# A change to a kernel

A Trainium2 kernel in raw Bass. Each change is traced through the code before it is run; then its result is given, and at the end why.

## The inputs

From the reference program:

~~~python
D_MODEL = 1024
BATCH = 1
SEQ = 256
DEPTH = 1
DEC_BATCH = 8
DEC_SEQ = 8
PAST_LEN = 2048
PAGE_SIZE = 128
MIX_WIDTH = D_MODEL
RET_WIDTH = MIX_WIDTH // 2
RET_HEADS = 4
RET_HEAD_DIM = RET_WIDTH // RET_HEADS
MLSTM_WIDTH = MIX_WIDTH - RET_WIDTH
MLSTM_HEADS = 4
MLSTM_HEAD_DIM = MLSTM_WIDTH // MLSTM_HEADS
CONV_WIDTH = 4
CHUNK = 128
ROPE_BASE = 10000.0
N_EXPERTS = 32
TOP_K = 4
D_FF = D_MODEL
SWIGLU_LIMIT = 7.0
SWIGLU_ALPHA = 1.702
EXPERT_BLOCK = 128
N_MOD = 6
EPS = 1e-6
PROJ_SIZES = (RET_WIDTH, RET_WIDTH, RET_WIDTH, RET_WIDTH, 2 * MLSTM_WIDTH, MLSTM_WIDTH, MLSTM_WIDTH, MLSTM_HEADS, MLSTM_HEADS)
PROJ_COLS = sum(PROJ_SIZES)
kernel_name = 'hybrid_retention_mlstm_moe_step'
_drawn_inputs = setup_inputs
def setup_inputs(seed: int = 0) -> dict:
    key = jax.random.key(seed)
    ks = iter(jax.random.split(key, 32))
    f32 = jnp.float32
    def nrm(shape, scale):
        return jax.random.normal(next(ks), shape, f32) * scale
    return {
        'x_prompt': nrm((BATCH, SEQ, D_MODEL), 1.0),
        'x_sample': nrm((DEC_BATCH, DEC_SEQ, D_MODEL), 1.0),
        'c_prompt': nrm((BATCH, D_MODEL), 1.0),
        'c_sample': nrm((DEC_BATCH, D_MODEL), 1.0),
        'state_ret': nrm((DEPTH, DEC_BATCH, RET_HEADS, RET_HEAD_DIM, RET_HEAD_DIM), 0.5),
        'state_mlstm_c': nrm((DEPTH, DEC_BATCH, MLSTM_HEADS, MLSTM_HEAD_DIM, MLSTM_HEAD_DIM), 0.5),
        'state_mlstm_n': nrm((DEPTH, DEC_BATCH, MLSTM_HEADS, MLSTM_HEAD_DIM), 0.5),
        'state_mlstm_m': nrm((DEPTH, DEC_BATCH, MLSTM_HEADS), 1.0),
        'state_conv': nrm((DEPTH, DEC_BATCH, CONV_WIDTH - 1, 2 * MLSTM_WIDTH), 1.0),
        'w_mod': nrm((DEPTH, D_MODEL, N_MOD * D_MODEL), 0.5 * D_MODEL ** -0.5),
        'b_mod': nrm((DEPTH, N_MOD * D_MODEL), 0.02),
        'g_mix': 1.0 + nrm((DEPTH, D_MODEL), 0.02),
        'g_ffn': 1.0 + nrm((DEPTH, D_MODEL), 0.02),
        'w_in': nrm((DEPTH, D_MODEL, PROJ_COLS), D_MODEL ** -0.5),
        'b_igate': nrm((DEPTH, MLSTM_HEADS), 0.1),
        'b_fgate': jnp.linspace(3.0, 6.0, MLSTM_HEADS, dtype=f32)[None, :] + nrm((DEPTH, MLSTM_HEADS), 0.1),
        'w_conv': nrm((DEPTH, CONV_WIDTH, 2 * MLSTM_WIDTH), CONV_WIDTH ** -0.5),
        'b_conv': nrm((DEPTH, 2 * MLSTM_WIDTH), 0.02),
        'g_ret': 1.0 + nrm((DEPTH, RET_HEADS, RET_HEAD_DIM), 0.02),
        'g_mlstm': 1.0 + nrm((DEPTH, MLSTM_HEADS, MLSTM_HEAD_DIM), 0.02),
        'w_out': nrm((DEPTH, MIX_WIDTH, D_MODEL), MIX_WIDTH ** -0.5),
        'w_router': nrm((DEPTH, D_MODEL, N_EXPERTS), D_MODEL ** -0.5),
        'b_router': nrm((DEPTH, N_EXPERTS), 0.01),
        'w_up': nrm((DEPTH, N_EXPERTS, D_MODEL, 2 * D_FF), D_MODEL ** -0.5),
        'b_up': nrm((DEPTH, N_EXPERTS, 2 * D_FF), 0.02),
        'w_down': nrm((DEPTH, N_EXPERTS, D_FF, D_MODEL), D_FF ** -0.5),
        'b_down': nrm((DEPTH, N_EXPERTS, D_MODEL), 0.02),
        'g_final': 1.0 + nrm((D_MODEL,), 0.02),
    }
def setup_inputs(seed=0):
    import zlib
    import numpy as np
    out = dict(_drawn_inputs(seed))
    spreads = {}
    factors = {'g_ffn': 3.414,
     'g_ret': 7.69,
     'g_mlstm': 8.0,
     'b_router': 5.831,
     'b_up': 8.0,
     'b_down': 33.583,
     'g_final': 9.349}
    for name, (base, spread) in spreads.items():
        noise = np.random.default_rng([zlib.crc32(name.encode()), seed]).standard_normal(out[name].shape)
        drawn = base * np.exp(spread * noise) if base else spread * noise
        out[name] = __import__('jax').numpy.asarray(drawn.astype(out[name].dtype))
    for name, factor in factors.items():
        out[name] = (out[name] * factor).astype(out[name].dtype)
    return out
~~~

## The kernel

This version passes the check below. Parts that the changes do not touch are left out, as marked.

~~~python
import numpy as np
import concourse.bass as bass
from concourse import mybir
from contextlib import ExitStack
D = 1024
KD = D // 128
SEQ, NSEQ, TS = 256, 8, 8
NTOK = SEQ + NSEQ * TS
NT = 3
ROWS = [128, 128, 64]
H = 4
HD = 128
# ... lines 13 to 54 left out
    t["slots"] = np.tile(np.arange(1, ROUNDS * 128 + 1, dtype=f), (128, 1))
# ... lines 56 to 64 left out
def build(nc, a):
# ... lines 66 to 71 left out
    with ctx:
        WORDS = 53200
        mem = ctx.enter_context(nc.sbuf_tensor("mem", [128, WORDS], F32))
# ... lines 75 to 127 left out
        nT = at(take(64), 2, 32)
        wg_off = take(KD * 8)
        wg = at(wg_off, KD, 8)
        ones_bf = at_bf(wg_off, 128)
        wr = at(take(KD * NE), KD, NE)
        selS_off = take(4 * 64)
        selS = at(selS_off, 4, 64); bsel_down = at_bf(selS_off, 128)
        pos = at(take(NT * 33), NT, 33)
        gate = at(take(NT * 33), NT, 33)
        route = at_bf(take(NT * NE // 2), NT, NE)
        brout = at(take(NE), NE)
        counts = at(take(35), 35)
        counts_i = mem[:, cursor[0]:cursor[0] + 35].bitcast(I32)
        take(35)
        hr = at(take(4), 4)
        mv2 = at(take(8), H, 2)
        top8 = at(take(24), NT, 8)
        idx8 = mem[:, cursor[0]:cursor[0] + 24].bitcast(U32).rearrange("p (t k) -> p t k", t=NT)
        take(24)
        idxf = at(take(24), NT, 8)
        nmax = at(take(4), 4)
        logit = at(take(96), NT, 32)
        pexp = at(take(96), NT, 32)
        ss = at(take(12), 12)
        halves = at(take(4), 4)
        rs = at(take(8), 8)
        B0 = cursor[0]
        o = B0
        hT = at(o, KD, NTOK)
        comb = at(o + 1280, 2, H, HD + 1)
        xg = at(o, KD, 128)
        Pg = at(o + 1024, NT, 128); G = at(o + 1408, NTOK)
        o += KD * NTOK
        modr = at(o, 12, 128)
        yd = at(o, 2, 512)
        gateA_p = at(o, D); gateA_s = at(o + D, 512)
        o += 1536
        modT = at(o, 48, 9); o += 432
        rk = at(o, NT, 512); rv = at(o + 1536, NT, 512); yfin = at(o, NT, D); prow = at(o + 1536, D)
        acc = yfin; o += 3072
        mo = at(o, NT, 512); rg = at(o + 1536, NT, 512); xin = at(o, NT, D)
        h2p = at_bf(o, 3, NT, D); o += 3072
        rq = at(o, NT, 512); crow = at(o, D)
        brow_late = at(o + 1024, 512); modr_late = at(o, 4, 128); nrm = at(o + 512, H, 128); o += 1536
        gateF_p = at(o, D); gateF_s = at(o + D, D)
        xpp = at(o, KD, 3 + SEQ); xps = at(o + KD * (3 + SEQ), KD, NSEQ, 3 + TS)
        o += KD * (3 + SEQ) + KD * NSEQ * (3 + TS)
        o5 = o
        qkT = at(o, KD, NTOK); o += KD * NTOK
        rT = at(o, KD, NTOK); xnT = rT; o += KD * NTOK
        x2 = at(o5, NT, D)
        lgT = at(o5 + 6144, NTOK)
        bias = at(o5 + 3072, 768)
        bias_parts = at_bf(o5 + 3840, 3, 768)
        gt_ = at(o5 + 3072, 2, 512); sg = at(o5 + 4096, 2, 512); li = at(o5 + 5120, 2, 512)
        actT = at(o5 + 6144, KD, 128); bparts = at_bf(o5 + 7168, 3 * D)
        gfin = li; yd_gated = sg; yd_last_gated = gt_
        yd_last = at(2 * SLOT, 2, 512); G_last = at(2 * SLOT + D, NTOK)
        assert o5 + 7168 + 1536 <= WORDS, o5 + 8704
        vaug = at(o, NT, H, HD + 1); o += NT * H * (HD + 1)
        Wm = at(o, NT, H, 128); o += 1536
        tmpA = at(o, H, 128); o += 512
        assert o <= WORDS, o
        o = 4 * SLOT
        S0_near = at(o, 2, NSEQ, HD + 1); brow = at(o, 512)
        o += 2 * NSEQ * (HD + 1)
        QM = at(o, 2, NSEQ, 72); QMF = at(o, 2, 576); o += 1152
        vmask0 = at(o, 2, 4, HD); convrow = at(o, D); lgTm = at(o, NTOK); o += 1024
        Cst = at(o, 2, H, HD + 1); gst = at(o, 4, 128); o += 2 * H * (HD + 1)
        sT = at(o, H, 128); cbuf = at(o, KD, 27); o += 512
        tmpB = at(o, H, 128); o += 512
        km = at(o, NT, 512); o += 1536
        gtok = at(o, NT, 8); o += 24
        nrow = at(o, 128); o += 128
        mlS = at(o, H, NSEQ); o += 32
        assert o <= 6 * SLOT, o
        def vmask(i):
            return vmask0[:, i % 2]
        def S0(i):
            return S0_near[:, i] if i < 2 else at(2 * SLOT + (i - 2) * NSEQ * (HD + 1), NSEQ, HD + 1)
# ... lines 208 to 213 stand in the diff
        def tmpA_v(n):
            return tmpA.rearrange("p h j -> p (h j)")[0:n, 0:H * n]
        sems = {}
        def S(name):
            if name not in sems:
                sems[name] = ctx.enter_context(nc.semaphore(name))
            return sems[name]
        loaded = [S(f"slot{c}_loaded") for c in range(4)]
        used = [S(f"slot{c}_used") for c in range(4)]
        UP, DOWN = 4, 4
        PIECES = UP + DOWN
        piece_in = [S(f"piece{c}_in") for c in range(PIECES)]
        piece_done = [S(f"piece{c}_done") for c in range(PIECES)]
        def up_slot(c, *shape):
            return at(c * SLOT, *shape)
        def down_slot(c, *shape):
            return at(4 * SLOT + c * SLOT // 2, *shape)
        def last_slot(c, *shape):
            return at(c * SLOT // 2, *shape)
        def dealt(k):
            return slice(256 * (k // 2) + k % 2, 256 * (k // 2) + 256, 2)
        def by_size(eng, count, f):
            if count is None:
                f(SIZES[3])
                return
            with eng.If(count <= SIZES[1]):
                with eng.If(count <= SIZES[0]):
                    f(SIZES[0])
                with eng.Else():
                    f(SIZES[1])
                eng.nop()
            with eng.Else():
                with eng.If(count <= SIZES[2]):
                    f(SIZES[2])
                with eng.Else():
                    f(SIZES[3])
                eng.nop()
        def flat(bank0, n):
            return psum[:, bank0:bank0 + -(-n // 512), :].rearrange("p b n -> p (b n)")[:, 0:n]
        def rows_of(t):
            return flat(2 if t < 2 else 6, D)
        def chained(eng, name):
            n = [0]
            def step(ins):
                n[0] += 1
                ins.then_inc(S(name), 1)
                eng.wait_ge(S(name), n[0])
            return step
        COL = {"rq": 0, "rk": 512, "rv": 1024, "rg": 1536, "mqk0": 2048, "mqk1": 2560, "mv": 3072, "mo": 3584}
        CH = (["mod0", "mod1", "mod2", "mod3", "mqk0", "mod4", "mqk1", "mod5", "rq", "mod10", "rk", "mod11",
               "mv", "rv", "rg", "mo", "mod6", "mod7", "mod8", "mod9", "out0", "out1"])
        NCH = len(CH)
        USES = [len(range(c, NCH, 4)) for c in range(4)]
        def chunk_source(name):
            if name.startswith("mod"):
                return a["mod_chunks"][int(name[3:])]
            if name.startswith("out"):
                return a["out_chunks"][int(name[3:])]
            return a["in_chunks"][COL[name] // 512]
        BANKS = 6
        OUTS = ["c", "mod0"] + [f"xnT{k}" for k in range(4)] + ["mod1"] + [f"xnT{k}" for k in range(4, KD)]
        OUTS += ["par", "nstate", "mod2", "modT0", "modT1", "mod3", "modT2", "modT3"]
        for n in range(4, 16):
            c = CH[n]
            if c.startswith("mod"):
                OUTS.append(c)
            elif c.startswith("mqk"):
                OUTS += [f"{c}_{m}" for m in range(4)]
                if c == "mqk1":
                    OUTS += ["gates", "gatesT"]
            else:
                OUTS += [f"{c}_{t}" for t in range(NT)]
                if c == "mv":
                    OUTS += [f"km{t}" for t in range(NT)] + ["conv0", "conv1"]
                if c == "rv":
                    OUTS += [f"rT{h}" for h in range(2 * H)]
                if c == "rg":
                    OUTS += ["gateA_s"]
        Q = {n: q for q, n in enumerate(OUTS)}
        NQ = len(OUTS)
# ... lines 294 to 301 left out
        def _(sp):
# ... lines 303 to 388 left out
            with sp.If(most > BIG_BLOCK):
# ... lines 390 to 396 left out
            with sp.Else():
# ... lines 398 to 405 left out
        def _(pe):
# ... lines 407 to 512 left out
            for n in range(4, 16):
# ... lines 514 to 520 left out
                if name.startswith("mqk"):
                    for m in range(4):
# ... lines 523 to 529 left out
                        if m == 3:
                            last.then_inc(used[n % 4], 1)
                            pe.wait_ge(used[n % 4], n // 4 + 1)
                            pe.nop().then_inc(S("projected"), 1)
                        else:
                            last.then_inc(S("projected"), 1)
                else:
                    for t in range(NT):
# ... lines 538 to 552 left out
                        if t == 2:
                            last.then_inc(used[n % 4], 1)
                            pe.wait_ge(used[n % 4], n // 4 + 1)
                            pe.nop().then_inc(S("projected"), 1)
# ... lines 557 to 792 left out
            pe.nop().then_inc(used[0], 1)
            out_product(2, 1)
            pe.wait_ge(S("outproj"), 6)
            pe.nop().then_inc(used[1], 1)
# ... lines 797 to 819 left out
            def gather(i, count, turned):
# ... lines 821 to 829 left out
                if turned is not None:
                    pe.wait_ge(S("actT_ready"), turned)
                if count is None:
                    products(128)
                    return
                with pe.If(count <= 64):
                    products(64)
                with pe.Else():
                    products(128)
            def up_products(slots, weights):
                if slots in (32, 96):
                    w = weights.rearrange("p (l n) -> p l n", l=2)
                    return [(psum[32 * q:32 * q + 32, g, :], slice(32 * g, 32 * g + 32), w[:, :, 256 * q:256 * q + 256])
                            for g in range(slots // 32) for q in range(4)]
                if slots == 64:
                    return [(psum[64 * q:64 * q + 64, lin, :], slice(0, 64),
                             weights[:, D * lin + 512 * q:D * lin + 512 * q + 512])
                            for lin in range(2) for q in range(2)]
                return [(psum[:, b, :], slice(0, 128), weights[:, 512 * b:512 * b + 512]) for b in range(4)]
            def up(ig, it, slots):
                pe.wait_ge(S("xg_ready"), ig + 1)
                for c in range(UP):
                    pe.wait_ge(piece_in[c], 16 * (it + 1))
                    for h in range(2):
                        for out, cols, moving in up_products(slots, up_slot(c, 2, 2 * D)[:, h, :]):
                            last = pe.matmul(out, xg[:, 2 * c + h, cols], moving, start=(c + h == 0), stop=False)
                    last.then_inc(piece_done[c], 1)
                pe.wait_ge(S("bsel_ready"), it + 1)
                for out, cols, moving in up_products(slots, bparts[:, 0:2 * D]):
                    last = pe.matmul(out, bsel[:, cols], moving, start=False, stop=True)
                last.then_inc(S("up_done"), 1)
            def turn_activations(it, slots):
                pe.wait_ge(S("act_ready"), it + 1)
                for j in range(KD * slots // 128):
                    last = pe.transpose(flat(4, D)[:, 128 * j:128 * j + 128],
                                        gt_.rearrange("p u (w i h) -> p u w h i", w=2, h=2)[:, j // 4, j // 2 % 2, j % 2, :],
                                        ident)
                last.then_inc(S("act_turned"), 1)
            def down(it, slots, end):
                home, place = (0, last_slot) if end else (UP, down_slot)
                tiles = 1 if slots == 96 else 128 // slots
                pieces = KD // tiles
                pe.wait_ge(S("actT_ready"), it + 2)
                pe.wait_ge(S("bsel_down_ready"), it + 1)
                for u in range(2):
                    pe.matmul(psum[0:slots, 6 + u, :], bsel_down[:, 0:slots],
                              bparts[:, 2 * D + 512 * u:2 * D + 512 * u + 512], start=True, stop=False)
                last = [None] * DOWN
                for j in range(pieces):
                    for u in range(2):
                        for q in range(tiles):
                            piece = q * pieces + j
                            c = piece // 2
                            if slots == 96:
                                turned = actT.rearrange("p j s -> p (j s)")[:, 0:8 * slots] \
                                    .rearrange("p (j s) -> p j s", j=KD)[:, piece, :]
                            else:
                                turned = actT[:, j, slots * q:slots * q + slots]
                            if last[c] is None:
                                if end:
                                    pe.wait_ge(S(f"last{c}_in"), 16)
                                else:
                                    pe.wait_ge(piece_in[UP + c], 16 * (it + 1))
                            last[c] = pe.matmul(psum[slots * q:slots * q + slots, 6 + u, :], turned,
                                                place(c, 2, D)[:, piece % 2, 512 * u:512 * u + 512],
                                                start=(j == 0 and q > 0), stop=(j == pieces - 1))
                for c in range(DOWN):
                    last[c].then_inc(piece_done[home + c], 1)
            def scatter(it, t):
                for u in range(2):
                    out = psum[:, (2, 0)[t] + u, :] if t < 2 else psum[64 * u:64 * u + 64, 3, :]
                    last = pe.matmul(out, G[:, tok(t)], yd[:, u, :], start=True, stop=True)
                last.then_inc(S("scattered"), 1)
            def turn_weights(n, bank):
                pe.wait_ge(S("Pg_ready"), n + 1)
                for t in range(NT):
                    rows = ROWS[t]
                    last = pe.transpose(psum[:, bank, tok(t)], Pg[0:rows, t, :], ident[0:rows, 0:rows])
                last.then_inc(S("Pg_turned"), 1)
            def expert(r, e, it, count, count_before, count_next):
                ig = r * (NE + 1) + e
                by_size(pe, count, lambda slots: up(ig, it, slots))
                gather(ig + 1, count_next, it + 1)
                pe.wait_ge(S("G_ready"), it + 1)
# ... lines 914 to 926 stand in the diff
                    with pe.If(e > 0):
                        by_size(pe, count_before, lambda slots: down(it - 1, slots, False))
                    with pe.Else():
                        pe.nop()
                pe.wait_ge(S("G_ready"), it + 2)
                pe.wait_ge(S("added"), 3 * it + 3 + CLEARED)
            def last_expert(its, count):
                turn_weights(its, 1)
                pe.wait_ge(S("y_copied"), its + 1)
                by_size(pe, count, lambda slots: down(its - 1, slots, True))
                pe.wait_ge(S("G_ready"), its + 1)
                for u in range(2):
                    pe.matmul(psum[64 * u:64 * u + 64, 0, :], G[:, tok(2)], yd[:, u, :], start=True, stop=False)
                pe.wait_ge(S("y_gated"), 2)
                for t in range(2):
                    for u in range(2):
                        pe.matmul(psum[:, 2 + 2 * t + u, :], G[:, tok(t)], yd_gated[:, u, :], start=True, stop=False)
                pe.wait_ge(S("G_ready"), its + 2)
                for u in range(2):
                    pe.wait_ge(S("y_copied"), its + 2 + u)
                    last = pe.matmul(psum[64 * u:64 * u + 64, 0, :], G_last[:, tok(2)], yd_last[:, u, :], start=False, stop=True)
                last.then_inc(S("last_scattered"), 1)
                pe.wait_ge(S("y_gated"), 4)
                for t in range(2):
                    for u in range(2):
                        last = pe.matmul(psum[:, 2 + 2 * t + u, :], G_last[:, tok(t)], yd_last_gated[:, u, :], start=False, stop=True)
                    last.then_inc(S("last_scattered"), 1)
            gather_first()
            pe.wait_ge(S("counts_ready"), 1)
            def count_at(i):
                where = slice(i, i + 1) if isinstance(i, int) else bass.ds(i, 1)
                return pe.value_load(counts_i[0:1, where], min_val=0, max_val=NTOK)
            with pe.Fori(0, NE) as e:
                expert(0, e, e, count_at(e + 1), count_at(e), count_at(e + 2))
            most = pe.value_load(counts_i[0:1, NE + 2:NE + 3], min_val=0, max_val=NTOK)
            with pe.If(most > BIG_BLOCK):
                for r in range(1, ROUNDS):
                    gather(r * (NE + 1), None, r * NE + 1)
                    expert(r, 0, r * NE, None, count_at(NE) if r == 1 else None, None)
                    with pe.Fori(1, NE) as e:
                        expert(r, e, r * NE + e, None, None, None)
                last_expert(NE * ROUNDS, None)
            with pe.Else():
                last_expert(NE, count_at(NE))
        @block.scalar
        def _(act):
            act.dma_start(xin[:, 0:2, :], a["x_prompt"][0].rearrange("(t p) d -> p t d", p=128)).then_inc(S("x_in"), 16)
            act.dma_start(xin[0:64, 2, :], a["x_sample"].rearrange("b t d -> (b t) d")).then_inc(S("x_in"), 16)
            act.dma_start(brow[0:12, :], a["b_mod"][0].rearrange("(n c) -> n c", n=12)).then_inc(S("brow_in"), 16)
            for dst, src in ((prow[0:4, :], a["w_conv"][0]), (prow[4:5, :], a["b_conv"]),
                             (prow[5:6, :], a["g_mix"]), (prow[6:7, :], a["g_ffn"]),
                             (prow[7:31, :], a["state_conv"][0].rearrange("b j n -> (b j) n")),
                             (prow[31:32, :], a["norm_gains"])):
                act.dma_start(dst, src).then_inc(S("params_in"), 16)
            act.dma_start(nrow[0:32, :], a["state_mlstm_n"][0].rearrange("b h d -> (b h) d")).then_inc(S("params_in"), 16)
            act.wait_ge(S("c_in"), 32)
            act.activation(crow[0:9, :], crow[0:9, :], ACT.Silu).then_inc(S("c_silu"), 1)
            def bank(q, n=128):
                return psum[0:n, q % BANKS, :]
            def evac(name, pairs):
                act.wait_ge(S("projected"), Q[name] + 1)
                for dst, src in pairs[:-1]:
                    act.copy(dst, src)
                act.copy(*pairs[-1]).then_inc(S("evacuated"), 1)
            def bq(name):
                return Q[name] % BANKS
            act.wait_ge(S("zeroed"), 1)
            evac("c", [(cT[:, :, 0:9], psum[:, 0, 0:256].rearrange("p (k c) -> p k c", k=KD)[:, :, 0:9])])
            def evac_mod(n):
                dst = gst[:, GATE_ROWS[n], :] if n in GATE_ROWS else modr[:, n, :]
                evac(f"mod{n}", [(dst, psum[:, bq(f"mod{n}"), 0:128])])
            def evac_modT(n):
                src = psum[:, bq(f"modT{n}"), 0:128].rearrange("p (t c) -> p t c", t=4)[:, :, 0:9]
                evac(f"modT{n}", [(modT[:, 4 * n:4 * n + 4, :], src)])
            act.wait_ge(S("x_in"), 32)
            junk = at(o5, D)
            for t in range(NT):
                if t:
                    act.wait_ge(S("squares"), t)
                act.activation(junk[0:ROWS[t], :], xin[0:ROWS[t], t, :], ACT.Square,
# ... lines 1007 to 1188 left out
            def copy_gathered(i, count):
# ... lines 1190 to 1193 left out
                if count is None:
                    copy(128)
                    return
                with act.If(count <= 64):
                    copy(64)
                with act.Else():
# ... lines 1200 to 1220 left out
            def copy_weights(it):
                act.wait_ge(S("Pg_turned"), it + 1)
                act.wait_ge(S("scattered"), 3 * it + 3)
                act.copy(G, psum[:, 2, 0:NTOK]).then_inc(S("G_ready"), 1)
            def take_up(ig, it, count, count_next):
                by_size(act, count, lambda slots: sigmoid(it, slots))
                copy_gathered(ig + 1, count_next)
            def expert(r, e, it, count, count_next):
                take_up(r * (NE + 1) + e, it, count, count_next)
                copy_weights(it)
                by_size(act, count, lambda slots: copy_turned(it, slots, True))
                act.copy(yd.rearrange("p u n -> p (u n)"), flat(6, D)).then_inc(S("y_copied"), 1)
            def last_expert(its):
                act.wait_ge(S("Pg_turned"), its + 1)
# ... lines 1235 to 1242 left out
            act.nop().then_inc(S("G_ready"), 1)
            act.nop().then_inc(S("actT_ready"), 1)
            act.nop().then_inc(S("y_copied"), 1)
# ... lines 1246 to 1250 left out
            count = count_at(1)
            take_up(0, 0, count, count_at(2))
            copy_weights(0)
            by_size(act, count, lambda slots: copy_turned(0, slots, False))
            act.nop().then_inc(S("y_copied"), 1)
# ... lines 1256 to 1258 left out
            with act.If(most > BIG_BLOCK):
# ... lines 1260 to 1264 left out
            with act.Else():
# ... lines 1266 to 1276 left out
        def _(pool):
# ... lines 1278 to 1395 left out
            with pool.If(most > BIG_BLOCK):
# ... lines 1397 to 1399 left out
            with pool.Else():
                pool.nop()
# ... lines 1402 to 1406 left out
        def _(dve):
# ... lines 1408 to 1681 left out
                dve.wait_ge(S("xn2_turned"), t + 1)
                src = flat(0, D).rearrange("p (k s) -> p k s", k=KD)
                if t < 2:
                    for k in range(KD):
                        last = TSC(hT[:, k, tok(t)], src[:, k, :], coefF[:, k, 0:1], modT[:, 24 + k, 0:1],
                                   ALU.mult, ALU.add)
                    last.then_inc(S("h2_ready"), 1)
                    return
                def seqs(v):
                    return v.rearrange("p k (b t) -> p k b t", b=NSEQ)
                def cols(v):
                    return v.unsqueeze(3).to_broadcast([128, KD, NSEQ, TS])
                dst = seqs(hT[:, :, SEQ:NTOK])
                step(TT(dst, seqs(src[:, :, 0:64]), cols(coefF[:, :, 1:9]), ALU.mult))
                TT(dst, dst, cols(modT[:, 24:32, 1:9]), ALU.add).then_inc(S("h2_ready"), 1)
            def leave_rest(t, part):
                n = ROWS[t]
                dve.wait_ge(S(f"part{part}"), t + 1)
                rest = yfin[0:n, t, :]
                if part == 0:
                    TT(rest, rows_of(t)[0:n], h2p[0:n, 0, t, :], ALU.subtract).then_inc(S("rest0"), 1)
                else:
                    TT(h2p[0:n, 2, t, :], rest, h2p[0:n, 1, t, :], ALU.subtract).then_inc(S("part2"), 1)
            def choose(t):
                n = ROWS[t]
                dve.wait_ge(S("logits"), t + 1)
                TT(logit[0:n, t, :], psum[0:n, 5, 32 * t:32 * t + 32], brout[0:n, :], ALU.add)\
                    .then_inc(S("logits_biased"), 1)
                dve.wait_ge(S("logits_biased"), t + 1)
                step(dve.max(top8[0:n, t, :], logit[0:n, t, :]))
                dve.max_index(idx8[0:n, t, :], top8[0:n, t, :], logit[0:n, t, :])
                last = TSC(nmax[0:n, t:t + 1], top8[0:n, t, 0:1], -1.0, None, ALU.mult)
                if t == NT - 1:
                    last.then_inc(S("softmax_in"), 1)
                    dve.wait_ge(S("softmax_in"), 1)
                else:
                    step(last)
                step(dve.tensor_copy(idxf[0:n, t, :], idx8[0:n, t, :]))
                for k in range(4):
                    if k == 0:
                        last = TSC(route[0:n, t, :], K("eidx")[0:n, :], idxf[0:n, t, 0:1], None, ALU.is_equal)
                    else:
                        last = STT(route[0:n, t, :], K("eidx")[0:n, :], idxf[0:n, t, k:k + 1], route[0:n, t, :],
                                   ALU.is_equal, ALU.add)
                    if k < 3:
                        step(last)
                last.then_inc(S("route_ready"), 1)
            def locate(t):
                n = ROWS[t]
                return TT(pos[0:n, t, 0:NE], psum[0:n, 5, 128 + 32 * t:160 + 32 * t], route[0:n, t, :], ALU.mult)
            residual(0, 0)
            residual(0, 1)
            normalise(0)
            residual(1, 0)
            modulate_tile(0)
            residual(1, 1)
            normalise(1)
            choose(0)
            leave_rest(0, 0)
            residual(2, 0)
            modulate_tile(1)
            residual(2, 1)
            leave_rest(0, 1)
            normalise(2)
            modulate_tile(2)
            choose(1)
            leave_rest(1, 0)
            choose(2)
            dve.wait_ge(S("route_ready"), NT)
            dve.wait_ge(S("places"), NT)
            for t in range(NT):
                last = locate(t)
            step(last)
            dve.wait_ge(S("P_zero"), 1)
            def one_hot(r, e, i):
                if not isinstance(i, int) or i > 0:
                    dve.wait_ge(S("gathered"), i)
                sl = K("slots")[:, bass.ds(r * 128, 128)] if not isinstance(r, int) else \
                    K("slots")[:, r * 128:r * 128 + 128]
                for t in range(NT):
                    n = ROWS[t]
                    last = TSC(P[0:n, t, :], sl[0:n, :], pos[0:n, t, bass.ds(e, 1)], None, ALU.is_equal)
                last.then_inc(S("P_ready"), 1)
            def weighted(r, e, slots):
                first = r * 128 if isinstance(r, int) else None
                sl = K("slots")[:, bass.ds(r * 128, 128)] if first is None else K("slots")[:, first:first + slots]
                for t in range(NT):
                    n = ROWS[t]
                    last = TSC(Pg[0:n, t, :].rearrange("p (q s) -> p q s", s=slots),
                               sl[0:n, :].unsqueeze(1).to_broadcast([n, 128 // slots, slots]),
                               pos[0:n, t, bass.ds(e, 1)], gate[0:n, t, bass.ds(e, 1)], ALU.is_equal, ALU.mult)
                last.then_inc(S("Pg_ready"), 1)
            def weights(r, e, count):
                by_size(dve, count, lambda slots: weighted(r, e, 128 if slots == 96 else slots))
            def swiglu(it, slots):
                n = 8 * slots
                g_, s_, l_ = (v.rearrange("p u n -> p (u n)")[:, 0:n] for v in (gt_, sg, li))
                gate_in = flat(0, n)
                lin_in = psum[:, 0, 256:512] if slots == 32 else flat(slots // 64, n)
                if slots == 96:
                    g_, s_, l_ = (v.rearrange("p (g n) -> p g n", g=3) for v in (g_, s_, l_))
                    gate_in = psum[:, 0:3, 0:256]
                    lin_in = psum[:, 0:3, 256:512]
                dve.wait_ge(S("up_done"), it + 1)
                TSC(g_, gate_in, 7.0, None, ALU.min).then_inc(S("gate_ready"), 1)
                TSC(l_, lin_in, 7.0, -7.0, ALU.min, ALU.max).then_inc(S("lin_clipped"), 1)
                dve.wait_ge(S("lin_clipped"), it + 1)
                dve.wait_ge(S("gate_ready"), it + 1)
                STT(l_, l_, 1.0, g_, ALU.add, ALU.mult).then_inc(S("lin_gated"), 1)
                dve.wait_ge(S("lin_gated"), it + 1)
                dve.wait_ge(S("sig_ready"), it + 1)
                TT(g_, l_, s_, ALU.mult).then_inc(S("act_ready"), 1)
            def expert(r, e, it, before, count, count_before):
# ... lines 1795 to 1801 stand in the diff
                    v = acc[:, t, :] if t < 2 else acc[:, 2, 0:512]
                    src = flat((2, 0, 3)[t], D if t < 2 else 512)
                    TT(v, v, src, ALU.add).then_inc(S("added"), 1)
                dve.wait_ge(S("added"), 3 * it + 3 + CLEARED)
            def finish(its):
                finish_step = chained(dve, "finish_step")
                dve.wait_ge(S("y_copied"), its + 1)
                for u in range(2):
                    TT(yd_gated[:, u, :], yd[:, u, :], gateF_p[:, 512 * u:512 * u + 512], ALU.mult)\
                        .then_inc(S("y_gated"), 1)
                finish_step(dve.tensor_copy(acc[0:64, 2, 512:D], acc[64:128, 2, 0:512]))
                for t in LAST_ORDER:
                    n = ROWS[t]
                    gate = gateF_p if t < 2 else gateF_s[0:64]
                    finish_step(TT(acc[0:n, t, :], acc[0:n, t, :], gate, ALU.mult))
                    finish_step(TT(x2[0:n, t, :], x2[0:n, t, :], acc[0:n, t, :], ALU.add))
                for c in range(DOWN):
                    dve.wait_ge(piece_done[c], its + 1)
                TT(yd_last_gated[:, 1, :], psum[:, 7, :], gateF_p[:, 512:D], ALU.mult).then_inc(S("y_gated"), 1)
                dve.wait_ge(S("y_copied"), its + 2)
                TT(yd_last_gated[:, 0, :], yd_last[:, 0, :], gateF_p[:, 0:512], ALU.mult).then_inc(S("y_gated"), 1)
                dve.wait_ge(S("last_scattered"), 1)
                for u in range(2):
                    cols = slice(512 * u, 512 * u + 512)
                    last = TT(acc[0:64, 2, cols], psum[64 * u:64 * u + 64, 0, :], gateF_s[0:64, cols], ALU.mult)
                finish_step(last)
                TT(x2[0:64, 2, :], x2[0:64, 2, :], acc[0:64, 2, :], ALU.add).then_inc(S("x3_ready"), 1)
                for t in range(2):
                    dve.wait_ge(S("last_scattered"), 2 + t)
                    TT(x2[:, t, :], x2[:, t, :], flat(2 + 2 * t, D), ALU.add).then_inc(S("x3_ready"), 1)
            one_hot(0, 0, 0)
            leave_rest(2, 0)
            leave_rest(1, 1)
            leave_rest(2, 1)
            dve.memset(counts[:, 0:1], 0.0)
            dve.memset(counts[:, NE + 1:NE + 2], 0.0)
            step(dve.tensor_copy(counts[:, 1:NE + 1], psum[:, 0, 0:32]))
            step(dve.reduce_max(counts[:, NE + 2:NE + 3], counts[:, 1:NE + 1], X))
            dve.tensor_copy(counts_i, counts).then_inc(S("counts_ready"), 1)
            dve.wait_ge(S("softmax_exp"), 1)
            for t in range(NT):
                n = ROWS[t]
                step(TT(pexp[0:n, t, :], pexp[0:n, t, :], route[0:n, t, :], ALU.mult))
                step(dve.reduce_sum(nmax[0:n, t:t + 1], pexp[0:n, t, :], X))
                step(dve.reciprocal(nmax[0:n, t:t + 1], nmax[0:n, t:t + 1]))
                step(TSC(gate[0:n, t, 0:NE], pexp[0:n, t, :], nmax[0:n, t:t + 1], None, ALU.mult))
            for part in range(3):
                dve.wait_ge(S(f"part{part}"), NT)
            dve.memset(acc, 0.0).then_inc(S("added"), 1)
            dve.wait_ge(S("added"), CLEARED)
            def count_at(i):
                where = slice(i, i + 1) if isinstance(i, int) else bass.ds(i, 1)
                return dve.value_load(counts_i[0:1, where], min_val=0, max_val=NTOK)
            one_hot(0, 1, 1)
# ... lines 1856 to 1862 stand in the diff
            with dve.If(most > BIG_BLOCK):
                for r in range(1, ROUNDS):
                    one_hot(r, 0, r * (NE + 1))
                    expert(r, 0, r * NE, (r - 1, NE - 1), None, count_at(NE) if r == 1 else None)
                    with dve.Fori(1, NE) as e:
                        expert(r, e, r * NE + e, (r, e - 1), None, None)
                weights(ROUNDS - 1, NE - 1, None)
                finish(NE * ROUNDS)
            with dve.Else():
                weights(0, NE - 1, count_at(NE))
                finish(NE)
            dve.wait_ge(S("gfin_in"), 16)
            for i, t in enumerate(LAST_ORDER):
                n = ROWS[t]
                dve.wait_ge(S("rstd3"), i + 1)
                STT(x2[0:n, t, :], x2[0:n, t, :], rs[0:n, t:t + 1], gfin.rearrange("p u n -> p (u n)")[0:n, :],
                    ALU.mult, ALU.mult).then_inc(S("y_final"), 1)
_OUTS = [("y_prompt", (1, SEQ, D)), ("y_sample", (NSEQ, TS, D)),
         ("ret_p", (1, 1, H, HD, HD)), ("c_p", (1, 1, H, HD, HD)), ("n_p", (1, 1, H, HD)), ("m_p", (1, 1, H)),
         ("conv_p", (1, 1, 3, D)),
         ("ret_s", (1, NSEQ, H, HD, HD)), ("c_s", (1, NSEQ, H, HD, HD)), ("n_s", (1, NSEQ, H, HD)),
         ("m_s", (1, NSEQ, H)), ("conv_s", (1, NSEQ, 3, D))]
def kernel(**inputs):
    import concourse.bacc as bacc
    from concourse.bass_utils import run_bass_kernel_spmd
    nc = bacc.Bacc("TRN2", target_bir_lowering=False, num_devices=1)
    arrays, aps = {}, {}
    def give(name, v):
        v = np.ascontiguousarray(v)
        arrays[f"in_{name}"] = v
        aps[name] = nc.dram_tensor(f"in_{name}", v.shape, mybir.dt.from_np(v.dtype), kind="ExternalInput").ap()
    for name, v in inputs.items():
        give(name, v)
    give("tables", np.concatenate(list(constant_tables().values()), axis=1))
    give("selectors", gate_selectors())
    w_in = np.asarray(inputs["w_in"])[0]
    def chunks(w):
        return w.reshape(KD, 128, -1, 512).transpose(2, 1, 0, 3).reshape(-1, 128, SLOT)
    give("mod_chunks", chunks(np.asarray(inputs["w_mod"])[0]))
    give("in_chunks", chunks(w_in[:, 0:4 * D]))
    give("out_chunks", chunks(np.asarray(inputs["w_out"])[0]))
    give("gate_cols", w_in[:, 4 * D:4 * D + 8].reshape(KD, 128, 8).transpose(1, 0, 2).reshape(128, KD * 8))
    give("norm_gains", np.concatenate([np.asarray(inputs["g_ret"])[0].reshape(1, -1),
                                       np.asarray(inputs["g_mlstm"])[0].reshape(1, -1)], axis=1))
    give("router_rows", np.asarray(inputs["w_router"])[0].reshape(KD, 128, NE).transpose(1, 0, 2).reshape(128, KD * NE))
    biases = np.concatenate([np.asarray(inputs["b_up"])[0], np.asarray(inputs["b_down"])[0]], axis=1)
    give("biases", biases.reshape(NE, 4, 768).transpose(1, 0, 2).reshape(128, 768))
    for name, shape in _OUTS:
        aps[name] = nc.dram_tensor(f"out_{name}", shape, mybir.dt.float32, kind="ExternalOutput").ap()
    aps["gate_rows"] = nc.dram_tensor("gate_rows", (32, 2 * D), mybir.dt.float32, kind="Internal").ap()
    build(nc, aps)
    r = run_bass_kernel_spmd(nc, [arrays], core_ids=[0])
    return tuple(r.results[0][f"out_{name}"] for name, _ in _OUTS)
~~~

## The check

Each version is built for the chip and then run in the instruction-level simulator with its race detector on. The run must end, and the outputs must be finite and agree with the reference within bounds. A version can fail by a data race, a semaphore race, a deadlock, NaN or inf, wrong values, a read of memory that it has not written, or a refusal by the build. The simulator fills memory that was never written with NaN and refuses most reads of bytes that still belong to an earlier tile.

## Change 1, to the kernel above

~~~diff
--- before.py
+++ after.py
@@ -208,6 +208,7 @@
         SMALL, STORES = 7, 6
         LAST_ORDER = (2, 0, 1)
         CLEARED = 1
+        BEHIND = 2
         SPLIT = [(0, 0), (1, 0), (0, 1), (2, 0), (1, 1), (0, 2), (2, 1), (1, 2), (2, 2)]
         def square_view(v, n):
             return v.rearrange("p h j -> p (h j)")[0:n, 0:H * n].rearrange("p (h j) -> p h j", h=H)
@@ -914,13 +915,27 @@
                 pe.wait_ge(S("y_copied"), it + 1)
                 pe.wait_ge(S("gate_ready"), it + 1)
                 pe.wait_ge(S("lin_clipped"), it + 1)
-                scatter(it, 0)
-                scatter(it, 1)
+                if count is None:
+                    scatter(it, 0)
+                    scatter(it, 1)
+                else:
+                    with pe.If(e >= BEHIND):
+                        scatter(it, 0)
+                        scatter(it, 1)
+                    with pe.Else():
+                        pe.nop().then_inc(S("scattered"), 1)
+                        pe.nop().then_inc(S("scattered"), 1)
                 pe.wait_ge(S("xg_ready"), ig + 2)
                 by_size(pe, count, lambda slots: turn_activations(it, slots))
                 pe.wait_ge(S("added"), 3 * it + 1 + CLEARED)
                 turn_weights(it, 2)
-                scatter(it, 2)
+                if count is None:
+                    scatter(it, 2)
+                else:
+                    with pe.If(e >= BEHIND):
+                        scatter(it, 2)
+                    with pe.Else():
+                        pe.nop().then_inc(S("scattered"), 1)
                 if count is None:
                     by_size(pe, count_before, lambda slots: down(it - 1, slots, False))
                 else:
@@ -1795,7 +1810,17 @@
                 one_hot(r, e + 1, r * (NE + 1) + e + 1)
                 weights(*before, count_before)
                 by_size(dve, count, lambda slots: swiglu(it, slots))
-                add_scattered(it)
+                if count is None:
+                    add_scattered(it)
+                else:
+                    with dve.If(e >= BEHIND):
+                        add_scattered(it)
+                        dve.nop()
+                    with dve.Else():
+                        no_addition()
+            def no_addition():
+                for t in range(NT):
+                    dve.nop().then_inc(S("added"), 1)
             def add_scattered(it):
                 for t in range(NT):
                     dve.wait_ge(S("scattered"), 3 * it + t + 1)
@@ -1856,7 +1881,7 @@
             count = count_at(1)
             weights(0, 0, count)
             by_size(dve, count, lambda slots: swiglu(0, slots))
-            add_scattered(0)
+            no_addition()
             with dve.Fori(1, NE) as e:
                 expert(0, e, e, (0, e - 1), count_at(e + 1), count_at(e))
             most = dve.value_load(counts_i[0:1, NE + 2:NE + 3], min_val=0, max_val=NTOK)
~~~

### Trace

Step 1. The diff, hunk by hunk.
- Hunk 1 adds `BEHIND = 2`, a Python integer.
- Hunk 2 (PE `expert`): when `count` is given and `e < 2`, `scatter(it, 0..1)` become two nops that raise `scattered`, and `scatter(it, 2)` becomes one more. This touches PSUM banks 0 to 3, `G`, `yd` and `scattered`.
- Hunk 3 (DVE `expert`): for `e < 2`, `add_scattered(it)` becomes `no_addition()`, three nops on `added`. This touches `acc`, `scattered` and `added`.
- Hunk 4 (DVE prologue): `add_scattered(0)` becomes `no_addition()`.

Step 2. Does skipping the first two scatters lose a contribution? At it=0 PE passes `G_ready` 1 and `y_copied` 1, both raised by ACT nops before any expert output exists. At it=1 `y_copied` 2 is again a nop in ACT's prologue. The first `down` is under `pe.If(e > 0)`, so it=1 runs `down(0)`, and its copy gives `y_copied` 3. The G copied at it=1 comes from the second `weights(0, 0)`, through `before = (0, e - 1)`. Expert 0 is therefore scattered at it=2. Trips 0 and 1 carry nothing, and the value is preserved.

Step 3. Do the semaphore totals match? `scattered` is 3 after it=0, 6 after it=1, and trip 2 raises it to 9 by matmuls. ACT's `copy_weights(it)` waits for 3, 6, 9. `added` starts at 1 from the memset and goes 4, 7, 10. PE waits for 3*it+2 and 3*it+4, which are 2 and 4 at it=0, 5 and 7 at it=1. At e=31 both engines take the full branch: `added` reaches 97 and `scattered` 96. Rounds from 1 on pass `count=None`, so e=0 there scatters normally. PE and DVE choose by the same e; DVE's trip 0 is its prologue. No count is left short, so no deadlock arises from this.

Step 4. Are the PSUM banks still guarded on the PE side? Before the skipped scatters PE still waits for `gate_ready` and `lin_clipped` at it+1, so swiglu's reads of banks 0 to 3 are done. `turn_weights(0, 2)` writes bank 2. ACT reads bank 2 only in `act.copy(G, psum[:, 2, 0:NTOK])`, after `Pg_turned`, and PE then waits for `G_ready` it+2 before the next trip. With no DVE addition there is no reader of the scattered banks. The G write at it=0 has no scatter reading G beside it either. These banks close.

Step 5. What does a nop's increment promise? The Trainium skill's PSUM page says that a nop is handled by the sequencer, which waits only for dispatch of earlier work, so its increment is no completion signal. On PE, the `scattered` nop at it=0 may fire with the transposes of `turn_weights` in flight. ACT also waits for `Pg_turned` it+1, raised by the last transpose itself, so the G copy closes. On DVE, the `added` nops may fire before swiglu's last product lands. PE reads `gt_` only after `act_ready` it+1, which that product raises. That closes too.

Step 6. Which waits left with the removed block? `add_scattered(it)` contains `dve.wait_ge(S("scattered"), 3 * it + t + 1)` for t = 0, 1, 2 and the closing wait on `added`. The wait with t=2 is met by the last matmul of `scatter(it, 2)`, and PE issues that after `turn_weights(it, 2)`. Matmuls complete in program order, by the skill's TensorE page. The old wait therefore also told DVE that the transposes of trip `it` had finished reading `Pg`. `no_addition()` waits for nothing. Is there another wait on DVE before the next write of `Pg`?

Step 7. DVE around the first trip, in order:
- `weights(0, 0, count)` writes Pg, and `Pg_ready` becomes 1.
- `swiglu(0)` waits for `up_done` 1, `lin_clipped` 1, `gate_ready` 1, `lin_gated` 1 and `sig_ready` 1.
- `no_addition()` issues three nops.
- `expert(1)` calls `one_hot(0, 2, 2)`, which waits for `gathered` 2 and writes P.
- `weights(0, 0, ...)` writes Pg again.

PE at it=0: `up(0)`, `gather(1)`, the waits, nops, the wait for `xg_ready` 2, `turn_activations(0)` behind `act_ready` 1, then `turn_weights(0, 2)` reading `Pg[0:rows, t, :]`. The body of `gather` is partly left out, but the numbering of `one_hot` (index i waits for `gathered` i, so that P is free of gather i-1) makes `gathered` 2 the end of `gather(1)`. PE issues `gather(1)` ahead of `turn_weights(0, 2)`. The `up_done` 1 and `sig_ready` 1 waits are earlier still.

Step 8. Does any PE wait hold the transposes ahead of DVE's write, or the reverse? `turn_weights(0)` needs `Pg_ready` >= 1, and a value of 2 also satisfies it. `added` >= 2 is met by a nop. Nothing PE raises after its transposes is waited for by DVE before the second `weighted` call. The next such wait is `up_done` 2 in `swiglu(1)`, which DVE reaches only after that call. DVE's TSC into `Pg` and PE's transposes out of `Pg` are unordered. The same data may be rewritten here, but these are still a write and a read of the same SBUF bytes.

Step 9. Trip 1 to trip 2. After `swiglu(1)` DVE takes the `Else` side. `expert(2)` waits for `gathered` 3, from `gather(2)` in PE's trip 1, again before `turn_weights(1, 2)`. Then `weights(0, 1, ...)` writes expert 1's weights over the expert 0 weights that PE turns in trip 1. If DVE runs ahead, G for expert 0 holds expert 1's gates in part, so this overlap can also corrupt values. From trip 2 on the `scattered` wait is back: `add_scattered(2)` waits for 9, behind `turn_weights(2)`, so a middle trip such as 16 and trip 31 are ordered.

Step 10. Other buffers that leaned on the lost wait. `gt_`, rewritten by `swiglu(1)`, is guarded by `up_done` 2, which follows `turn_activations(0)` in PE order. P is guarded by `gathered`. `acc` is written by DVE alone in the printed loops, and the memset is followed by `dve.wait_ge(S("added"), CLEARED)`. The increments of `scattered` and `added` in these trips come each from one engine: nops first, and engine increments only later. No semaphore race is visible. The new nops and branches have no operands in memory.

Step 11. Weighing. Counts and mathematics hold, and no hang is seen. The fault is the missing order between PE's transposes of `Pg` at trips 0 and 1 and DVE's next `weighted` write. A race detector should meet it at the first repeat of `weights(0, 0)`. Wrong values at trip 2 are only possible and come later. The forecast is a data race on `Pg`.

Verdict before the run: it fails with a data race (chance of passing: 6 in 100).

### Result

The version failed with a data race.

~~~text
RaceCondition: Single-core race (core 0)
WRITE(mem) without proper synchronization with prior op READ(mem) which is PE instruction #1402, but this WRITE is only synchronized with PE instructions through #1395.
Prior Instruction I-2382 :  PE Matmult wait:S[Pg_ready]>=R[PE_tmp_2164] out=[dt.float32@psum_set+1024:[[4096, 128], [1, 128]]] in=[dt.float32@mem_set+24576:[[53200, 128], [1, 128]], dt.float32@mem_set+30449:[[53200, 128], [1, 128]]] start_tensor_calc=True stop_tensor_calc=True is_transpose=True tile_size=(128, 128) tile_position=(0, 0) 
Current Instruction I-5407 : DVE TensorScalarPtr out=[dt.float32@mem_set+30449:[[53200, 128], [1, 128]]] in=[dt.float32@mem_set+26596:[[53200, 128], [1, 128]], dt.float32@mem_set:R[DVE_tmp_5412][[53200, 128], [1, 1]], dt.float32@mem_set:R[DVE_tmp_5418][[53200, 128], [1, 1]]] op0=AluOpType.is_equal reverse0=False op1=AluOpType.mult reverse1=False apply_transpose=False is_tensor_scalar_addr=False is_scalar_tensor_tensor=False is_tensor_tensor_scan=False negate_second_output=False 
~~~

## Trying a fix

Steps 6 to 9 found it: PE #1402, a transpose reading `Pg` at 30449, races DVE's `weighted` write there, ordered only through #1395. `no_addition()` must wait for `Pg_turned` it+1, after its first nop, because `turn_weights` itself waits for `added` 3*it+2.

~~~diff
--- before.py
+++ after.py
@@ -1818,7 +1818,9 @@
                         dve.nop()
                     with dve.Else():
-                        no_addition()
-            def no_addition():
-                for t in range(NT):
+                        no_addition(it)
+            def no_addition(it):
+                dve.nop().then_inc(S("added"), 1)
+                dve.wait_ge(S("Pg_turned"), it + 1)
+                for t in range(1, NT):
                     dve.nop().then_inc(S("added"), 1)
             def add_scattered(it):
@@ -1882,5 +1884,5 @@
             weights(0, 0, count)
             by_size(dve, count, lambda slots: swiglu(0, slots))
-            no_addition()
+            no_addition(0)
             with dve.Fori(1, NE) as e:
                 expert(0, e, e, (0, e - 1), count_at(e + 1), count_at(e))
~~~

`Pg_turned` is raised by the last transpose, so DVE's next `weighted` write follows all reads at trips 0 and 1. The first nop lifts `added` to 2 and 5, exactly what PE needs before transposing, so no cycle arises; totals stay 4 and 7. From trip 2 the old `scattered` wait holds. The remaining risk is a left-out Pool or ACT line that leaned on the skipped scatters, which looks small. Chance of passing: 83 in 100.

The patched version passed the check.

The passing run confirms that `Pg_turned` closes the overlap and that the risk guessed from left-out Pool or ACT lines did not show; the patched version was not run on a chip. The patch cures the fault but gives up the overlap of the following `one_hot` with the transposes. "`no_addition()` must wait" is too strong: `expert` could wait for `Pg_turned` `it` just before `weights(*before, count_before)`. The wait for `added` 3*it+2 is not in `turn_weights` itself, which waits only for `Pg_ready`; it stands in PE's `expert`, just before the call `turn_weights(it, 2)`.

## Why change 1 failed

The rule, from the code and the race message: an engine that overwrites a buffer read by another engine needs a wait on an increment ordered after that read. Before the change, DVE's wait for `scattered` 3*it+3 supplied it, since `scatter(it, 2)` follows `turn_weights(it, 2)` on PE and matmuls complete in program order (TensorE page).

A chip is exposed too, since engines are ordered only by semaphores. Trip 0's overlap rewrites the same weights, but `expert(2)` can write expert 1's weights while PE still turns expert 0's (not run).

The trace in hindsight. The forecast was right, and by the real cause. Step 6 decided it by listing the waits that left with `add_scattered`; steps 7 and 8 found no substitute before the next `weighted` write.

Step 4's statement that ACT reads bank 2 only in the copy of `G` leans on left-out lines, since the bodies of `sigmoid` and `copy_turned` are not printed.

Step 7 took `gathered` 2 as the end of `gather(1)` from the numbering in `one_hot`, since the body of `gather` is left out; step 10's closing of P leans on the same. The failing run settles that these waits do not cover the transposes. It does not show the value damage of step 9. The pass of the patched version bears out the counts of step 3.

To carry over. When a skipped block contained semaphore waits, list every buffer those waits protected, directly or not, such as one read by work the other engine finishes before the awaited increment, and check that some other order stands before its next conflicting access.
